# A change to a kernel

A Trainium2 kernel in raw Bass. Each change is traced through the code before it is run; then its result is given, and at the end why.

## The inputs

From the reference program:

~~~python
D_MODEL = 1024
BATCH = 1
SEQ = 512
DEPTH = 1
HEAD_DIM = 64
SB_WIDTH = D_MODEL // 2
N_HEADS_SB = SB_WIDTH // HEAD_DIM
DSA_WIDTH = D_MODEL // 2
N_HEADS_DSA = DSA_WIDTH // HEAD_DIM
KV_DIM = HEAD_DIM
IDX_HEADS = 8
IDX_DIM = 64
INDEX_TOPK_MAX = 256
BLOCK_Q = 128
REL_BUCKETS = 32
REL_MAX_DIST = 128
N_EXPERTS = 16
N_GROUPS = 4
EXPERTS_PER_GROUP = N_EXPERTS // N_GROUPS
TOP_K = 2
D_EXPERT = D_MODEL // 2
N_MOD = 6
EPS = 1e-6
IN_SIZES = [SB_WIDTH, SB_WIDTH, SB_WIDTH,
            DSA_WIDTH, KV_DIM, KV_DIM,
            IDX_HEADS * IDX_DIM, IDX_DIM, IDX_HEADS,
            D_MODEL, D_MODEL]
N_IN = int(sum(IN_SIZES))
IN_OFFSETS = [int(o) for o in np.cumsum(IN_SIZES)[:-1]]
kernel_name = "hybrid_stickbreak_dsa_grouped_moe_adaln"
_drawn_inputs = setup_inputs
def setup_inputs(seed: int = 0) -> dict:
    key = jax.random.key(seed)
    ks = jax.random.split(key, 20)
    f32 = jnp.float32
    nrm = lambda k, shape, s: jax.random.normal(k, shape, f32) * s
    return {
        "x": nrm(ks[0], (BATCH, SEQ, D_MODEL), 1.0),
        "c": nrm(ks[1], (BATCH, D_MODEL), 1.0),
        "w_ada": nrm(ks[2], (DEPTH, D_MODEL, N_MOD * D_MODEL), 0.5 * D_MODEL ** -0.5),
        "b_ada": nrm(ks[3], (DEPTH, N_MOD * D_MODEL), 0.02),
        "norm1_g": 1.0 + nrm(ks[4], (DEPTH, D_MODEL), 0.02),
        "w_in": nrm(ks[5], (DEPTH, D_MODEL, N_IN), D_MODEL ** -0.5),
        "q_norm_g": 1.0 + nrm(ks[6], (DEPTH, HEAD_DIM), 0.02),
        "k_norm_g": 1.0 + nrm(ks[7], (DEPTH, KV_DIM), 0.02),
        "rel_bias": nrm(ks[8], (REL_BUCKETS, N_HEADS_DSA), 0.5),
        "w_o_a": nrm(ks[9], (DEPTH, SB_WIDTH, D_MODEL), SB_WIDTH ** -0.5),
        "w_o_b": nrm(ks[10], (DEPTH, DSA_WIDTH, D_MODEL), DSA_WIDTH ** -0.5),
        "w_out": nrm(ks[11], (DEPTH, D_MODEL, D_MODEL), D_MODEL ** -0.5),
        "norm2_g": 1.0 + nrm(ks[12], (DEPTH, D_MODEL), 0.02),
        "router_w": nrm(ks[13], (D_MODEL, N_EXPERTS), D_MODEL ** -0.5),
        "router_b": nrm(ks[14], (N_EXPERTS,), 0.01),
        "w_gate": nrm(ks[15], (DEPTH, N_EXPERTS, D_MODEL, D_EXPERT), D_MODEL ** -0.5),
        "w_up": nrm(ks[16], (DEPTH, N_EXPERTS, D_MODEL, D_EXPERT), D_MODEL ** -0.5),
        "w_down": nrm(ks[17], (DEPTH, N_EXPERTS, D_EXPERT, D_MODEL), D_EXPERT ** -0.5),
    }
def setup_inputs(seed=0):
    import zlib
    import numpy as np
    out = dict(_drawn_inputs(seed))
    spreads = {}
    factors = {'norm1_g': 5.329,
     'q_norm_g': 8.0,
     'k_norm_g': 8.0,
     'rel_bias': 3.441,
     'norm2_g': 3.106,
     'router_b': 3.045}
    for name, (base, spread) in spreads.items():
        noise = np.random.default_rng([zlib.crc32(name.encode()), seed]).standard_normal(out[name].shape)
        drawn = base * np.exp(spread * noise) if base else spread * noise
        out[name] = __import__('jax').numpy.asarray(drawn.astype(out[name].dtype))
    for name, factor in factors.items():
        out[name] = (out[name] * factor).astype(out[name].dtype)
    return out
~~~

## The kernel

This version passes the check below. Parts that the changes do not touch are left out, as marked.

~~~python
from contextlib import ExitStack
import numpy as np
import concourse.bass as bass
from concourse import mybir
F32 = mybir.dt.float32
F32R = mybir.dt.float32r
BF16 = mybir.dt.bfloat16
I32 = mybir.dt.int32
ALU = mybir.AluOpType
ACT = mybir.ActivationFunctionType
AX = mybir.AxisListType
P = 128
D = 1024
S = 512
KD = D // P
NT = S // P
DH = 64
HEADS = 8
HW = HEADS * DH
TOPK = min(256, S // 4)
N_EXP = 16
GROUPS = 4
EPG = N_EXP // GROUPS
F_EXP = D // 2
EPS = 1e-6
BUCKETS = 32
BUCKET_DIST = 128
BIAS_LEN = 640
SCALE = DH ** -0.5
BIG_NEG = -1.0e30
FUTURE = -3.0e38
TAKEN = -2.0e38
PASSES = S // P
C_QA, C_KA, C_VA, C_QB = 0, HW, 2 * HW, 3 * HW
C_KVB = 4 * HW
C_QI = C_KVB + 2 * DH
# ... lines 37 to 42 stand in the diff
CH = 2048
EC = 6
E_RAW = 3
E_SPL = 4
def bucket_onehot():
    dist = np.maximum(S - 1 - np.arange(BIAS_LEN), 0)
    exact = BUCKETS // 2
    f = np.maximum(dist, 1).astype(np.float32)
    large = exact + (np.log(f / np.float32(exact)) / np.float32(np.log(BUCKET_DIST / exact))
                     * np.float32(BUCKETS - exact)).astype(np.int32)
    b = np.where(dist < exact, dist, np.minimum(large, BUCKETS - 1))
    return (np.arange(BUCKETS)[:, None] == b[None, :]).astype(np.float32)
def hybrid_layer(nc, x, c, w_ada, b_ada, norm1_g, w_in, q_norm_g, k_norm_g, rel_bias, w_o_a, w_o_b,
                 w_out, norm2_g, router_w, router_b, w_gate, w_up, w_down, onehot, out):
    mod_d = nc.dram_tensor("mod_scratch", [2, 1, 2 * D], F32, kind="Internal").ap()
    bias_d = nc.dram_tensor("bias_scratch", [HEADS, BIAS_LEN], F32, kind="Internal").ap()
    toep_d = nc.dram_tensor("toeplitz_scratch", [P, HEADS, S], F32, kind="Internal").ap()
    BASE = 16640
    def at(name, shape, dt, kb):
        assert BASE + kb * 1024 + int(np.prod(shape[1:])) * (2 if dt == BF16 else 4) <= 229368
        return nc.alloc_sbuf_tensor_at(name, [P] + shape, dt, offset=BASE + int(kb * 1024))
    raw = [at(f"raw{i}", [CH], F32, 8 * i) for i in range(RAW)]
# ... lines 65 to 70 left out
    xres = at("xres", [NT, D], F32, 112)
    qkn = at("qkn", [NT, 10, DH], F32, 112)
    masks = at("masks", [NT, S], BF16, 112)
    toep = [at("toepA", [4, S], F32, 116), at("toepB", [4, S], F32, 174)]
    score = [at(f"score{i}", [S], F32, 124 + 2 * i) for i in range(2)]
    qaT = at("qaT", [4, S], F32, 128)
    kaT = at("kaT", [4, S], F32, 136)
    qiT = at("qiT", [4, S], F32, 144)
    qbT = at("qbT", [4, S], F32, 152)
    oaT = [at("oaT_hi", [4, S], F32R, 128), at("oaT_lo", [4, S], F32R, 136)]
    obT = [at("obT_hi", [4, S], F32R, 152), at("obT_lo", [4, S], F32R, 144)]
    va = at("va", [NT, HW], F32, 160)
    kiT = at("kiT", [S], F32, 168)
    kbT = at("kbT", [S], F32, 170)
    vb = at("vb", [NT, P], F32, 172)
    oh_sb = at("oh_sb", [BIAS_LEN], F32, 128)
    rel_sb = at("rel_sb", [HEADS], F32, 131)
    bv_sb = at("bv_sb", [BIAS_LEN], F32, 132)
# ... lines 89 to 95 stand in the diff
    amp1 = at("amp1", [D], F32, 194)
    g1row = at("g1row", [D], F32, 198)
    qk_sq = at("qk_sq", [NT, 10, DH], F32, 174)
    sp_len = sum(S - P * i for i in range(NT))
    spb = [at(f"sp{i}", [sp_len], F32, 174 + 5 * i) for i in range(2)]
    ab = [at(f"ab{i}", [sp_len], F32, 184 + 5 * i) for i in range(2)]
    sig = [at(f"sig_tmp{i}", [S], F32, 194 + 2 * i) for i in range(2)]
    rel = [at(f"relu_tmp{i}", [S], F32, 198 + 2 * i) for i in range(2)]
    lrow = [at(f"lrow{i}", [S], F32, 182 + 2 * i) for i in range(4)]
    pT = [at("pT0", [NT, S], F32, 190), at("pT1", [NT, S], F32, 160)]
    gsig = [at("gsig0", [4, S], F32, 174), at("gsig1", [4, S], F32, 160)]
    merged = at("merged", [KD, S], F32, 182)
    etmp = [at(f"etmp{i}", [S], F32, 198 + 2 * i) for i in range(2)]
    gate1 = at("gate1", [D], F32, 168)
    junk = at("junk", [D], F32, 128)
    h2f = [at(f"h2f{i}", [D], F32, (160, 164, 174, 178)[i]) for i in range(NT)]
    shift2 = at("shift2", [D], F32, 144)
    amp2 = at("amp2", [D], F32, 148)
    g2row = at("g2row", [D], F32, 152)
# ... lines 115 to 123 left out
    yacc = at("yacc", [NT, D], F32, 128)
    hgT_hi = at("hgT_hi", [2, KD, P], F32R, 144)
    hgT_lo = at("hgT_lo", [2, KD, P], F32R, 152)
    ye_hi = [at("ye_hi0", [D], F32R, 160), at("ye_hi1", [D], F32R, 186)]
    ye_lo = [at("ye_lo0", [D], F32R, 164), at("ye_lo1", [D], F32R, 190)]
# ... lines 129 to 134 left out
    gate2 = at("gate2", [D], F32, 186)
# ... lines 136 to 147 left out
    ones = tiny("ones", [P])
    negones = tiny("negones", [P])
    negtri = tiny("negtri", [P])
    before = tiny("before", [P])
# ... lines 152 to 156 left out
    sc_col = tiny("sc_col", [KD])
    qkg = tiny("qkg", [2 * DH])
# ... lines 159 to 161 left out
    wi = tiny("wi", [NT, HEADS])
# ... lines 163 to 168 left out
    with ExitStack() as ctx:
        ps = [ctx.enter_context(nc.psum_tensor(f"ps{i}", [P, 512], F32)) for i in range(8)]
        def sem(name):
            return ctx.enter_context(nc.semaphore(name))
        wk = w_in[0].rearrange("(c k p) n -> c p k n", k=4, p=P)
        def cols(buf, n0, n1, nk=4):
            return buf[:, :].rearrange("p (k n) -> p k n", k=nk)[:, :, n0:n1]
        chunks = []
        def add_w(name, pieces, nk=4):
            chunks.append((name, nk, pieces))
        def add_in(name, col):
            for h in range(2):
                add_w(name, [(0, 512, wk[h][:, :, col:col + 512])])
        ada = w_ada[0].rearrange("(k p) n -> k p n", p=P)
        ada_list = [(f"ada{part}", 1, [(0, 2 * D, ada[k][:, part * 2 * D:(part + 1) * 2 * D].unsqueeze(1))])
                    for part in range(3) for k in range(KD)]
        chunks += ada_list[:KD]
        add_in("qa", C_QA)
        add_in("ka", C_KA)
        add_in("va", C_VA)
# ... lines 189 to 196 stand in the diff
            mixed.append(ch)
            if rest:
                mixed.append(rest.pop(0))
        chunks = mixed + rest
        oak = w_o_a[0].rearrange("(k p) n -> p k n", p=P)
        obk = w_o_b[0].rearrange("(k p) n -> p k n", p=P)
        for half in range(2):
            add_in(f"ga{half}", C_GA + 512 * half)
            add_w(f"oa{half}", [(0, 512, oak[:, :, 512 * half:512 * half + 512])])
            add_in(f"gb{half}", C_GB + 512 * half)
            add_w(f"ob{half}", [(0, 512, obk[:, :, 512 * half:512 * half + 512])])
        wo = w_out[0].rearrange("(c k p) n -> c p k n", k=4, p=P)
        for half in range(2):
            for h in range(2):
                add_w(f"wo{half}", [(0, 512, wo[h][:, :, 512 * half:512 * half + 512])])
        N_RAW = len(chunks)
        assert N_RAW % RAW == 0
        first = {}
        for n, ch in enumerate(chunks):
            first.setdefault(ch[0], []).append(n)
        w_of = {}
        for n, ch in enumerate(chunks):
            if not ch[0].startswith("ada"):
                w_of[n] = len(w_of)
        N_W = len(w_of)
        slot_count, fill = [0] * RAW, []
        for n, ch in enumerate(chunks):
            slot_count[n % RAW] += 16 * len(ch[2])
            fill.append(slot_count[n % RAW])
        raw_in = [sem(f"raw_in{i}") for i in range(RAW)]
        chunk_split = sem("chunk_split")
        hi_ready = sem("hi_ready")
        w_used = sem("w_used")
        ld_x, ld_c, ld_rows, ld_small, ld_rel = (sem(n) for n in ("ld_x", "ld_c", "ld_rows", "ld_small", "ld_rel"))
        ld_toepA, ld_toepB, ld_x2, ld_g1, ld_r2, ld_g2 = (
            sem(n) for n in ("ld_toepA", "ld_toepB", "ld_x2", "ld_gate1", "ld_rows2", "ld_gate2"))
        ld_bada = sem("ld_bada")
        ld_toepR, toep_ps, toep_sb, st_toep = sem("ld_toepR"), sem("toep_ps"), sem("toep_sb"), sem("st_toep")
        st_bias, st_mod, st_out = sem("st_bias"), sem("st_mod"), sem("st_out")
        const_ready = sem("const_ready")
        pool_chain = sem("pool_chain")
        dve_chain = sem("dve_chain")
        act_chain = sem("act_chain")
        sc_ready = sem("sc_ready")
        bias_ps, bias_sb = sem("bias_ps"), sem("bias_sb")
        seg_ready = sem("seg_ready")
        evac = [sem("evac_low"), sem("evac_high")]
        h_ss, h_rs, h_rows, hT_ps, hT_hi, hT_sp = (sem(n) for n in ("h_ss", "h_rs", "h_rows", "hT_ps", "hT_hi", "hT_sp"))
        qk_var, qk_sd, qk_norm = sem("qk_var"), sem("qk_sd"), sem("qk_norm")
        z_ps, z_soft, sp_ready, s_ps, a_ready = (
            sem(n) for n in ("z_ps", "z_soft", "sp_ready", "s_ps", "a_ready"))
        oa_ps, oa_hi, oa_sp = sem("oa_ps"), sem("oa_hi"), sem("oa_sp")
        side_ps, side_sb = sem("side_ps"), sem("side_sb")
        score_ok, score_cut = sem("score_ok"), sem("score_cut")
        mask_ready = sem("mask_ready")
        l_ps, l_sb, p_exp, p_norm, pT_ps, pT_sb = (
            sem(n) for n in ("l_ps", "l_sb", "p_exp", "p_norm", "pT_ps", "pT_sb"))
        ob_ps, ob_hi, ob_sp = sem("ob_ps"), sem("ob_hi"), sem("ob_sp")
        merged_ok, m_hi, m_sp = sem("merged_ok"), sem("m_hi"), sem("m_sp")
        x1_ready, h2_ss, h2_sd, h2_rows, h2_hiR, h2_sp = (
            sem(n) for n in ("x1_ready", "h2_ss", "h2_sd", "h2_rows", "h2_hi_ready", "h2_split"))
        h2T_ps, h2T_sb, r_ps, r_exp, r_sel, pos_ps, route_ok = (
            sem(n) for n in ("h2T_ps", "h2T_sb", "router_ps", "router_exp", "route_sel", "pos_ps", "route_ok"))
        r_lg = sem("router_logits")
        sel_ready, hg_ps, hg_hi, hg_sp, g_ps, u_ps, silu_ok, hid_ok, hidT_ps, hidT_h, hidT_sp = (
            sem(n) for n in ("sel_ready", "hg_ps", "hg_hi", "hg_split", "gate_ps", "up_ps", "silu_ok", "hid_ok",
                             "hidT_ps", "hidT_hi", "hidT_split"))
        y_ps, y_hi, y_sp, selT_ps, selT_sb, sc_ps, yadd = (
            sem(n) for n in ("y_ps", "y_hi", "y_split", "selT_ps", "selT_sb", "scatter_ps", "yadd"))
        posm_ok = sem("posm_ok")
        ws_ps, ws_sb, moe_over = sem("slot_weight_ps"), sem("slot_weight_sb"), sem("moe_over")
        out_sb = sem("out_sb")
        SEGS = [("ada0", 0, None), ("qa", 0, True), ("ka", 1, True), ("va", 0, False), ("qi", 1, True),
                ("ada1", 0, None), ("misc", 1, None), ("qb", 0, False), ("ada2", 1, None)]
# ... lines 271 to 274 left out
        def seg_done(name, m):
            return 4 * seg_at[name] + m + 1
# ... lines 277 to 279 left out
        def bank(name, m):
            return ps[4 * SEGS[seg_at[name]][1] + m]
        used, n_used = [], 0
        for name, _, _ in SEGS:
            for n in first[name] if name[:3] != "ada" else []:
                if n == first[name][-1] or name == "misc":
                    used.append(("seg", seg_done(name, 3)))
# ... lines 287 to 290 left out
        STEPS = [(h, i) for h in range(HEADS) for i in range(NT - 1, -1, -1)]
        OFF = [sum(S - P * j for j in range(i)) for i in range(NT)]
        side = [[] for _ in STEPS]
        for i in range(1, NT):
            for h in range(HEADS):
# ... lines 296 to 299 left out
        UNITS = [(i, h) for i in range(NT) for h in range(HEADS)]
        block = ctx.enter_context(nc.Block())
        @block.sync
        def _(sp):
            sp.dma_start(c_col[:, :], c[0].rearrange("(k p) -> p k", p=P),
                         allow_slow_non_contiguous=True).then_inc(ld_c, 16)
            def load(n):
                if n >= RAW:
                    sp.wait_ge(chunk_split, n - RAW + 1)
                name, nk, pieces = chunks[n]
                for a, b, src in pieces:
                    sp.dma_start(cols(raw[n % RAW], a, b, nk), src).then_inc(raw_in[n % RAW], 16)
# ... lines 312 to 317 left out
            def expert_loads(q6, e, b):
# ... lines 319 to 321 left out
                for cc in range(EC):
# ... lines 323 to 325 left out
                    sp.dma_start(raw[r][:, :].rearrange("p (k n) -> p k n", k=nk),
# ... lines 327 to 336 left out
                        for b in range(2):
                            expert_loads(p * (N_EXP * EC) + q * (2 * EC), q * 2 + b, b)
                sp.nop()
            ov = out[0].rearrange("(t p) d -> p t d", p=P)
            for tt in range(NT):
                sp.wait_ge(out_sb, tt + 1)
                sp.dma_start(ov[:, tt], xres[:, tt]).then_inc(st_out, 16)
            sp.wait_ge(st_out, 16 * NT)
        @block.gpsimd
        def _(pool):
            n_chain = [0]
            def link(ins):
                n_chain[0] += 1
                ins.then_inc(pool_chain, 1)
                pool.wait_ge(pool_chain, n_chain[0])
# ... lines 352 to 359 stand in the diff
            tri(flip, 1.0, ALU.not_equal, 1 - P, 1, 1)
            link(pool.memset(ident[:, :], 0.0))
            tri(ident, 1.0, ALU.not_equal, 0, 1, -1)
            link(pool.memset(identb[:, :], 0.0))
            tri(identb, 1.0, ALU.not_equal, 0, 1, -1)
            link(pool.memset(ones[:, :], 1.0))
            link(pool.memset(negones[:, :], -1.0))
            link(pool.memset(negtri[:, :], -1.0))
            tri(negtri, 0.0, ALU.is_ge, 0, 1, -1)
            link(pool.memset(before[:, :], 1.0))
            tri(before, 0.0, ALU.is_gt, 0, -1, 1)
            link(pool.memset(neg_ge[:, :], BIG_NEG))
            tri(neg_ge, 0.0, ALU.is_ge, 0, 1, -1)
            link(pool.memset(neg_gt[:, :], BIG_NEG))
            tri(neg_gt, 0.0, ALU.is_gt, 0, -1, 1)
            link(pool.memset(epsc[:, :], EPS))
            pool.iota(iota[:, :], pattern=[[1, P]], base=0, channel_multiplier=0,
                      allow_small_or_imprecise_dtypes=True).then_inc(const_ready, 1)
            pool.dma_start(qkg[:, 0:DH], q_norm_g.partition_broadcast(P).rearrange("p a d -> p (a d)")).then_inc(ld_small, 16)
            pool.dma_start(qkg[:, DH:2 * DH], k_norm_g.partition_broadcast(P).rearrange("p a d -> p (a d)")).then_inc(ld_small, 16)
            pool.dma_start(rw[:, :, :], router_w.rearrange("(k p) e -> p k e", p=P)).then_inc(ld_small, 16)
            pool.dma_start(rb[:, :], router_b.partition_broadcast(P)).then_inc(ld_small, 16)
            pool.wait_ge(bias_sb, 1)
            pool.dma_start(bias_d, bv_sb[0:HEADS, :]).then_inc(st_bias, 16)
            pool.wait_ge(st_bias, 16)
            pool.dma_start(toep_r[:, :, :], bass.AP(tensor=bias_d.tensor, offset=0,
                                                    ap=[[1, P], [BIAS_LEN, HEADS], [1, S]])).then_inc(ld_toepR, 16)
# ... lines 387 to 395 stand in the diff
            pool.wait_ge(evac[1], half_before("ada2") + 4)
            pool.dma_start(mod_d[1], modrow[0:1, :]).then_inc(st_mod, 16)
            for i in range(1, NT):
                pool.wait_ge(score_ok, HEADS * i)
                cut = score[(i - 1) % 2][:, P * i:P * i + P]
                pool.affine_select(out=cut, in_=cut, compare_op=ALU.is_ge, fill=FUTURE, base=0,
                                   pattern=[[-1, P]], channel_multiplier=1).then_inc(score_cut, 1)
                if i == 2:
                    pool.wait_ge(st_toep, 16)
                    pool.wait_ge(side_ps, 1 + max(n for n, t in enumerate(SIDE) if t[0] == "tr"))
                    pool.dma_start(toep[0][:, :, :], toep_d[:, 0:4]).then_inc(ld_toepA, 16)
            pool.wait_ge(s_ps, len(STEPS))
            pool.dma_start(toep[1][:, :, :], toep_d[:, 4:8]).then_inc(ld_toepB, 16)
            pool.wait_ge(l_sb, len(UNITS))
            pool.wait_ge(st_mod, 32)
            pool.dma_start(xres[:, :, :], x[0].rearrange("(t p) d -> p t d", p=P)).then_inc(ld_x2, 16)
            pool.dma_start(gate1[:, :], mod_d[0][:, 0:D].partition_broadcast(P).rearrange("p a d -> p (a d)")).then_inc(ld_g1, 16)
            pool.wait_ge(seg_ready, seg_done("ob1", 3))
            for dst, src in ((shift2, mod_d[0][:, D:2 * D]), (amp2, mod_d[1][:, 0:D]), (g2row, norm2_g)):
                pool.dma_start(dst[:, :], src.partition_broadcast(P).rearrange("p a d -> p (a d)")).then_inc(ld_r2, 16)
            pool.wait_ge(moe_over, 1)
            pool.dma_start(gate2[:, :], mod_d[1][:, D:2 * D].partition_broadcast(P).rearrange("p a d -> p (a d)")).then_inc(ld_g2, 16)
        @block.tensor
        def _(pe):
# ... lines 420 to 428 left out
            def seg(name, X):
                stationary = SEGS[seg_at[name]][2]
                if half_before(name):
                    pe.wait_ge(evac[SEGS[seg_at[name]][1]], half_before(name))
                raws = first[name]
                for ci, n in enumerate(raws):
                    split_ready(n)
                    for m in range(4):
                        for k in range(4):
                            kk = 4 * ci + k
                            go, end = ci == 0 and k == 0, ci == len(raws) - 1 and k == 3
                            xs = slice(0, S) if stationary else slice(P * m, P * m + P)
                            xx = tuple(part[:, kk, xs] for part in X)
                            if stationary:
                                last = three(bank(name, m)[:, :], wpart(w_of[n], k, P * m, P * m + P), xx, go, end)
                            else:
                                last = three(bank(name, m)[:, :], xx, wpart(w_of[n], k, 0, 512), go, end)
                        if ci == len(raws) - 1:
                            last.then_inc(seg_ready, 1)
                        elif m == 3:
                            last.then_inc(w_used, 1)
            def ada_seg(part):
                name = f"ada{part}"
                if half_before(name):
# ... lines 453 to 459 stand in the diff
            pe.matmul(ps[6][0:HEADS, 0:512], rel_sb[0:BUCKETS, :], oh_sb[0:BUCKETS, 0:512], start=True, stop=True)
            pe.matmul(ps[7][0:HEADS, 0:BIAS_LEN - 512], rel_sb[0:BUCKETS, :], oh_sb[0:BUCKETS, 512:BIAS_LEN],
                      start=True, stop=True).then_inc(bias_ps, 1)
            pe.wait_ge(ld_toepR, 16)
            for h in range(HEADS):
                if h >= 4:
                    pe.wait_ge(toep_sb, h - 3)
                pe.matmul(ps[h % 4][:, :], flip[:, :], toep_r[:, h, :], start=True, stop=True).then_inc(toep_ps, 1)
            pe.wait_ge(toep_sb, HEADS)
            ada_seg(0)
            for tt in range(NT):
                pe.wait_ge(h_rows, tt + 1)
                for g in range(2):
                    n = 2 * tt + g
                    if n == 0:
# ... lines 475 to 480 left out
                    last.then_inc(hT_ps, 1)
            pe.wait_ge(hT_sp, 2 * NT)
            H = (act_hi, act_lo)
            seg("qa", H)
            seg("ka", H)
            seg("va", H)
            seg("qi", H)
            ada_seg(1)
            pe.wait_ge(evac[1], half_before("misc"))
            ma, mb = first["misc"]
            split_ready(mb)
            def misc_group(o, n0, n1, tt):
                for kk in range(KD):
                    w = w_of[(ma, mb)[kk // 4]]
                    if tt is None:
                        last = three(o, wpart(w, kk % 4, n0, n1), tuple(x_[:, kk, :] for x_ in H), kk == 0, kk == KD - 1)
                    else:
# ... lines 498 to 510 stand in the diff
            pe.wait_ge(evac[1], half_before("oa0"))
            def head(t, h, c0, c1):
                o = DH * (h % 2)
                return t[o:o + DH, h // 2, c0:c1]
            def z(n):
                h, i = STEPS[n]
                if n >= 4:
                    pe.wait_ge(a_ready, n - 3)
                pe.matmul(ps[n % 4][:, 0:S - P * i], head(kaT, h, P * i, P * i + P), head(qaT, h, P * i, S),
                          start=True, stop=False, skip_group_check=True).then_inc(z_ps, 1)
            def suffix(n):
                h, i = STEPS[n]
                pe.wait_ge(sp_ready, n + 1)
                for j in range(NT - 1, i - 1, -1):
                    lhs = negtri if j == i else negones
# ... lines 526 to 539 left out
            def side_task(kind, a, h):
# ... lines 541 to 545 left out
                if kind == "idx":
                    last = pe.matmul(o[:, 0:P * (a + 1)], head(qiT, h, P * a, P * a + P),
                                     kiT[DH * (h % 2):DH * (h % 2) + DH, 0:P * (a + 1)], start=True, stop=True)
                else:
                    pe.wait_ge(qk_norm, 1)
                    for tt in range(NT):
                        last = pe.transpose(o[:, P * tt:P * tt + P],
                                            qkn[:, tt, 2 * a:2 * a + 2].rearrange("p h d -> p (h d)"), ident[:, :])
# ... lines 554 to 565 left out
            def logits(u):
# ... lines 567 to 573 left out
                pe.matmul(o, head(qbT, h, P * i, P * i + P), kbT[DH * (h % 2):DH * (h % 2) + DH, 0:n],
# ... lines 575 to 585 left out
            def av_b(i, g):
# ... lines 587 to 590 left out
                for b in range(i + 1):
                    last = pe.matmul(ps[5 + n % 2][:, :], vb[:, b, :], pT[n % 2][:, b, :], start=(b == 0), stop=(b == i))
# ... lines 593 to 597 left out
            av_a(HEADS - 1)
            pe.wait_ge(oa_sp, HEADS)
# ... lines 600 to 633 left out
            pe.wait_ge(evac[0], half_before("wo0") + 4)
            turn_rows(0)
            pe.wait_ge(ld_small, 64)
            pe.wait_ge(evac[1], half_before("wo1") + 1)
# ... lines 638 to 642 left out
            for tt in range(NT):
                o = ps[5][:, N_EXP * tt:N_EXP * tt + N_EXP]
                for t2 in range(tt):
                    pe.matmul(o, ones[:, :], comb[:, t2, :], start=(t2 == 0), stop=False)
                last = pe.matmul(o, before[:, :], comb[:, tt, :], start=(tt == 0), stop=True)
            for tt in range(NT):
                last = pe.matmul(ps[6][:, 0:N_EXP], ones[:, :], comb[:, tt, :], start=(tt == 0), stop=(tt == NT - 1))
            last.then_inc(pos_ps, 1)
            def gather(X, units):
                for u in units:
# ... lines 653 to 656 left out
                    for kk in (2 * u, 2 * u + 1):
                        for tt in range(NT):
                            for n, part in enumerate((h2_hi, h2_lo)):
                                last = pe.matmul(ps[2 + u % 2][:, 2 * P * (kk % 2):2 * P * (kk % 2) + 2 * P],
                                                 part[:, tt, P * kk:P * kk + P], sel[:, tt, :, :],
# ... lines 662 to 693 left out
            def expert(X, e, b, first_, last_):
# ... lines 695 to 734 left out
                for cc in range(4, 6):
                    pe.wait_ge(chunk_split, EC * X + cc + 1 + N_RAW)
                    s_ = (EC * b + cc) % E_SPL
                    for n in range(2):
                        for k in range(2):
                            f = 2 * (cc - 4) + k
                            a = D * k + 512 * n
# ... lines 742 to 766 left out
        def _(act):
            n_chain = [0]
            def link(ins):
                n_chain[0] += 1
                ins.then_inc(act_chain, 1)
                act.wait_ge(act_chain, n_chain[0])
            def high(n):
                w = w_of[n]
                act.wait_ge(raw_in[n % RAW], fill[n])
                if w >= SPL:
                    kind, value = used[w - SPL]
                    act.wait_ge(seg_ready if kind == "seg" else w_used, value)
                nk = 4
                top = max(b for _, b, _ in chunks[n][2])
                act.activation(cols(w_hi[w % SPL], 0, top, nk), cols(raw[n % RAW], 0, top, nk), ACT.Copy
                               ).then_inc(hi_ready, 1)
            act.wait_ge(ld_c, 16)
            act.activation(sc_col[:, :], c_col[:, :], ACT.Silu).then_inc(sc_ready, 1)
            act.wait_ge(bias_ps, 1)
            act.activation(bv_sb[0:HEADS, 0:512], ps[6][0:HEADS, 0:512], ACT.Copy)
            act.activation(bv_sb[0:HEADS, 512:BIAS_LEN], ps[7][0:HEADS, 0:BIAS_LEN - 512], ACT.Copy).then_inc(bias_sb, 1)
            for h in range(HEADS):
                act.wait_ge(toep_ps, h + 1)
                act.activation(toep_f[:, h, :], ps[h % 4][:, :], ACT.Copy).then_inc(toep_sb, 1)
# ... lines 791 to 797 left out
            act.activation(st[:, :, 1:2], st[:, :, 0:1], ACT.Sqrt, bias=epsc[:, 0:1], scale=1.0 / D).then_inc(h_rs, 1)
# ... lines 799 to 802 left out
            for m in range(2):
                act.wait_ge(seg_ready, seg_done("ada0", m))
                act.activation(shift1[:, 512 * m:512 * m + 512], bank("ada0", m)[:, :], ACT.Copy).then_inc(evac[0], 1)
            for n in range(2 * NT):
                act.wait_ge(hT_ps, n + 1)
                tt, g = n // 2, n % 2
                act.activation(act_hi[:, 4 * g:4 * g + 4, P * tt:P * tt + P],
                               ps[4 + n % 4][:, :].rearrange("p (k s) -> p k s", k=4), ACT.Copy).then_inc(hT_hi, 1)
            high(next(todo))
            def seg_copy(name, dst, scale=1.0):
                half = SEGS[seg_at[name]][1]
                for m in range(4):
                    act.wait_ge(seg_ready, seg_done(name, m))
                    act.activation(dst[:, m, :], bank(name, m)[:, :], ACT.Copy, scale=scale).then_inc(evac[half], 1)
            for name, dst, scale in (("qa", qaT, SCALE), ("ka", kaT, 1.0), ("va", va, 1.0), ("qi", qiT, 1.0)):
                high(next(todo))
                if name == "qa":
                    act.wait_ge(st_toep, 16)
                seg_copy(name, dst, scale)
                high(next(todo))
            def mod_rows(part):
                name = f"ada{part}"
                if part == 1:
                    act.wait_ge(h_rows, NT)
                else:
                    act.wait_ge(st_mod, 16)
                for m in range(4):
                    act.wait_ge(seg_ready, seg_done(name, m))
                    act.activation(modrow[0:1, 512 * m:512 * m + 512], bank(name, m)[0:1, :], ACT.Copy
                                   ).then_inc(evac[SEGS[seg_at[name]][1]], 1)
            mod_rows(1)
# ... lines 834 to 848 stand in the diff
                act.activation(qkn[:, m, 0:8, :].rearrange("p h d -> p (h d)"), bank("qb", m)[:, :], ACT.Copy
                               ).then_inc(evac[0], 1)
            high(next(todo))
            mod_rows(2)
            act.wait_ge(qk_var, 1)
            act.activation(st[:, :, :], st[:, :, :], ACT.Sqrt, bias=epsc[:, 0:1], scale=1.0 / DH).then_inc(qk_sd, 1)
            n_side = [0]
            def side_task(kind, a, h):
                n = n_side[0]
                n_side[0] += 1
                act.wait_ge(side_ps, n + 1)
                o = ps[6 + n % 2]
                if kind == "idx":
                    k = HEADS * (a - 1) + h
                    if k >= 2:
                        act.wait_ge(score_ok, k - 1)
                    act.activation(rel[k % 2][:, 0:P * (a + 1)], o[:, 0:P * (a + 1)], ACT.Relu).then_inc(side_sb, 1)
                else:
                    dst = qbT[:, a, :] if a < 4 else kbT[:, :]
                    act.activation(dst, o[:, :], ACT.Copy, scale=SCALE if a < 4 else 1.0).then_inc(side_sb, 1)
# ... lines 869 to 885 left out
            def oa_high(h):
                act.wait_ge(oa_ps, h + 1)
                o = DH * (h % 2)
                act.activation(oaT[0][o:o + DH, h // 2, :], ps[4 + h % 2][o:o + DH, :], ACT.Copy).then_inc(oa_hi, 1)
# ... lines 890 to 906 left out
            def pT_copy(u):
# ... lines 908 to 912 left out
                act.activation(pT[n % 2][:, 0:i + 1, P * (h % 4):P * (h % 4) + P],
                               ps[3 + u % 2][:, 0:P * (i + 1)].rearrange("p (b s) -> p b s", b=i + 1), ACT.Copy
                               ).then_inc(pT_sb, 1)
            def ob_high(n):
                i, g = n // 2, n % 2
                act.wait_ge(ob_ps, n + 1)
                for r in range(2):
                    o = DH * r
                    act.activation(obT[0][o:o + DH, 2 * g:2 * g + 2, P * i:P * i + P],
                                   ps[5 + n % 2][o:o + DH, :].rearrange("p (e r s) -> p e r s", e=2, r=2)[:, :, r, :],
                                   ACT.Copy).then_inc(ob_hi, 1)
            exps(0)
            oa_high(HEADS - 1)
# ... lines 926 to 932 left out
            def gate_sig(name):
# ... lines 934 to 936 left out
                for m in range(4):
                    act.wait_ge(seg_ready, seg_done(name, m))
                    if nth >= 2:
                        act.wait_ge(evac[1], half_before(f"o{name[1]}0") + 4)
                    act.activation(gsig[k][:, m, :], bank(name, m)[:, :], ACT.Sigmoid).then_inc(evac[half], 1)
# ... lines 942 to 949 left out
            for k in range(KD):
                act.wait_ge(merged_ok, k + 1)
                act.wait_ge(seg_ready, seg_done("gb1", 3))
                act.activation(act_hi[:, k, :], merged[:, k, :], ACT.Copy).then_inc(m_hi, 1)
            for nxt in todo:
                high(nxt)
            def mean_square(tt):
# ... lines 957 to 961 left out
                act.activation(st[:, tt, 3:4], st[:, tt, 2:3], ACT.Sqrt, bias=epsc[:, 0:1], scale=1.0 / D
                               ).then_inc(h2_sd, 1)
            def rows_high(tt):
                act.wait_ge(h2_rows, tt + 1)
                if tt == 2:
                    act.wait_ge(seg_ready, seg_done("wo1", 3))
                act.activation(h2_hi[:, tt, :], h2f[tt][:, :], ACT.Copy).then_inc(h2_hiR, 1)
            def rows_turned(tt):
                for g in range(2):
                    n = 2 * tt + g
                    act.wait_ge(h2T_ps, n + 1)
                    act.activation(h2T[:, 4 * g:4 * g + 4, P * tt:P * tt + P],
                                   ps[n % 4][:, :].rearrange("p (k s) -> p k s", k=4), ACT.Copy).then_inc(h2T_sb, 1)
# ... lines 975 to 983 left out
            def high_e(X, cc, b):
# ... lines 985 to 991 left out
                elif cc < SPL:
                    kind, value = used[max(w for w in range(N_W) if w % SPL == cc)]
                    act.wait_ge(seg_ready if kind == "seg" else w_used, value)
                else:
                    act.wait_ge(chunk_split, N_RAW)
                act.activation(e_hi[s_][:, :], raw[z_ % E_RAW][:, :], ACT.Copy).then_inc(hi_ready, 1)
# ... lines 998 to 1003 left out
            def y_high(X, b):
# ... lines 1005 to 1007 left out
                for n in range(2):
                    act.activation(ye_hi[b][:, 512 * n:512 * n + 512], ps[5 + n][:, :], ACT.Copy).then_inc(y_hi, 1)
            def hg_high(X, u):
                act.wait_ge(hg_ps, 2 * X + u + 1)
                act.activation(hgT_hi[:, :, 2 * u:2 * u + 2, :].rearrange("p b k s -> p k b s"),
                               ps[2 + u % 2][:, :].rearrange("p (k b s) -> p k b s", k=2, b=2), ACT.Copy).then_inc(hg_hi, 1)
            def selT_copy(X, b):
# ... lines 1015 to 1017 left out
                act.activation(selT[b][:, :, :], ps[7][:, :].rearrange("p (t s) -> p t s", t=NT), ACT.Copy
                               ).then_inc(selT_sb, 1)
            def weight_copy(X):
# ... lines 1021 to 1023 left out
                act.activation(slot_w[:, :], ps[7][:, 0:2], ACT.Copy).then_inc(ws_sb, 2)
            def expert(X, b, first_, last_):
# ... lines 1026 to 1042 left out
                act.activation(hidT_hi[:, :, :], ps[4][:, :].rearrange("p (k s) -> p k s", k=4), ACT.Copy
# ... lines 1044 to 1079 left out
                act.nop()
        @block.vector
        def _(dve):
            n_chain = [0]
            def link(ins):
                n_chain[0] += 1
                ins.then_inc(dve_chain, 1)
                dve.wait_ge(dve_chain, n_chain[0])
            def low(n):
                w = w_of[n]
                dve.wait_ge(hi_ready, w + 1)
                top = max(b for _, b, _ in chunks[n][2])
                hi, lo, r = (cols(t, 0, top) for t in (w_hi[w % SPL], w_lo[w % SPL], raw[n % RAW]))
                dve.tensor_tensor(lo, r, hi.bitcast(F32), ALU.subtract).then_inc(chunk_split, 1)
            def ada_step(n):
                part, k = int(chunks[n][0][3]), n_ada[0] % KD
                n_ada[0] += 1
# ... lines 1097 to 1103 stand in the diff
            dve.wait_ge(sc_ready, 1)
            todo = iter(range(N_RAW))
            def raw_chunks(count):
                for _ in range(count):
                    n = next(todo, None)
                    if n is not None:
                        low(n) if n in w_of else ada_step(n)
            raw_chunks(KD)
            dve.wait_ge(h_rs, 1)
            link(dve.reciprocal(st[:, :, 1:2], st[:, :, 1:2]))
            dve.wait_ge(ld_rows, 16)
            for m in range(2, 4):
                dve.wait_ge(seg_ready, seg_done("ada0", m))
                a = 512 * (m - 2)
                dve.scalar_tensor_tensor(out=amp1[:, a:a + 512], in0=bank("ada0", m)[:, :], scalar=1.0,
                                         in1=g1row[:, a:a + 512], op0=ALU.add, op1=ALU.mult).then_inc(evac[0], 1)
            dve.wait_ge(evac[0], 4)
            for tt in range(NT):
                if tt >= 2:
                    dve.wait_ge(hT_ps, 2 * (tt - 1))
# ... lines 1124 to 1145 left out
            dve.wait_ge(evac[0], half_before("qb") + 4)
            dve.wait_ge(evac[1], half_before("ada2"))
            dve.wait_ge(seg_ready, seg_done("ada2", 3))
            qv = qkn[:, :, :, :].rearrange("p t h d -> p (t h d)")
# ... lines 1150 to 1153 left out
            for tt in range(NT):
                link(dve.tensor_tensor(qkn[:, tt], qkn[:, tt], st[:, tt, :].unsqueeze(2).broadcast_to([P, 10, DH]), ALU.mult))
            dve.wait_ge(ld_small, 64)
            for tt in range(NT):
                dve.tensor_tensor(qkn[:, tt, 0:8], qkn[:, tt, 0:8],
                                  qkg[:, 0:DH].unsqueeze(1).broadcast_to([P, 8, DH]), ALU.mult)
                last = dve.tensor_tensor(qkn[:, tt, 8:10], qkn[:, tt, 8:10],
                                         qkg[:, DH:2 * DH].unsqueeze(1).broadcast_to([P, 2, DH]), ALU.mult)
# ... lines 1162 to 1172 left out
            def oa_low(h):
                o = DH * (h % 2)
                dve.wait_ge(oa_hi, h + 1)
                dve.tensor_tensor(oaT[1][o:o + DH, h // 2, :], ps[4 + h % 2][o:o + DH, :],
                                  oaT[0][o:o + DH, h // 2, :].bitcast(F32), ALU.subtract).then_inc(oa_sp, 1)
            n_side, rounds = [0], []
            def side_task(kind, a, h):
# ... lines 1180 to 1183 left out
                k = HEADS * (a - 1) + h
# ... lines 1185 to 1187 left out
                if h == 0:
                    dve.tensor_scalar(sc, rel[k % 2][:, 0:w], wi[:, a, h:h + 1], None, ALU.mult).then_inc(score_ok, 1)
                else:
                    dve.scalar_tensor_tensor(out=sc, in0=rel[k % 2][:, 0:w], scalar=wi[:, a, h:h + 1], in1=sc,
                                             op0=ALU.mult, op1=ALU.add).then_inc(score_ok, 1)
                dve.wait_ge(score_ok, k + 1)
                if h == HEADS - 1:
# ... lines 1195 to 1216 left out
            def rows(u):
# ... lines 1218 to 1237 left out
            def ob_low(n):
                i, g = n // 2, n % 2
                for r in range(2):
                    o = DH * r
                    dve.wait_ge(ob_hi, 2 * n + r + 1)
                    hi = obT[0][o:o + DH, 2 * g:2 * g + 2, P * i:P * i + P]
                    dve.tensor_tensor(obT[1][o:o + DH, 2 * g:2 * g + 2, P * i:P * i + P],
                                      ps[5 + n % 2][o:o + DH, :].rearrange("p (e r s) -> p e r s", e=2, r=2)[:, :, r, :],
                                      hi.bitcast(F32), ALU.subtract).then_inc(ob_sp, 1)
            dve.wait_ge(a_ready, len(STEPS) )
            dve.wait_ge(oa_ps, HEADS - 1)
            rows(0)
            oa_low(HEADS - 1)
            for u in range(len(UNITS)):
                if rounds and u < HEADS:
# ... lines 1253 to 1255 left out
                if u + 1 < len(UNITS):
                    rows(u + 1)
# ... lines 1258 to 1263 left out
            def gated(name):
                half, k = int(name[2]), {"a": 0, "b": 1}[name[1]]
                for m in range(4):
                    j = 4 * half + m
                    dve.wait_ge(seg_ready, seg_done(name, m))
                    dve.wait_ge(evac[0], half_before(f"g{name[1]}{half}") + m + 1)
                    if k == 0:
                        dve.tensor_tensor(merged[:, j, :], bank(name, m)[:, :], gsig[0][:, m, :], ALU.mult).then_inc(evac[1], 1)
                        dve.wait_ge(evac[1], half_before(name) + m + 1)
                    else:
                        t = etmp[m % 2][:, :]
                        dve.tensor_tensor(t, bank(name, m)[:, :], gsig[1][:, m, :], ALU.mult).then_inc(evac[1], 1)
                        dve.wait_ge(evac[1], half_before(name) + m + 1)
# ... lines 1277 to 1286 left out
            def residual(half, m):
                name = f"wo{half}"
                dve.wait_ge(seg_ready, seg_done(name, m))
                t = etmp[m % 2][:, :]
                a = slice(512 * half, 512 * half + 512)
                dve.tensor_tensor(t, bank(name, m)[:, :], gate1[:, a], ALU.mult).then_inc(evac[half], 1)
                dve.wait_ge(evac[half], half_before(name) + m + 1)
# ... lines 1294 to 1319 left out
            def low_e(X, cc, b):
# ... lines 1321 to 1323 left out
                dve.tensor_tensor(e_lo[s_][:, :], raw[z_ % E_RAW][:, :], e_hi[s_][:, :].bitcast(F32), ALU.subtract
# ... lines 1325 to 1379 left out
            def hg_low(X, u):
                dve.wait_ge(hg_hi, 2 * X + u + 1)
                part = lambda t: t[:, :, 2 * u:2 * u + 2, :].rearrange("p b k s -> p k b s")
                dve.tensor_tensor(part(hgT_lo), ps[2 + u % 2][:, :].rearrange("p (k b s) -> p k b s", k=2, b=2),
                                  part(hgT_hi).bitcast(F32), ALU.subtract).then_inc(hg_sp, 1)
# ... lines 1385 to 1465 left out
_INS = ["x", "c", "w_ada", "b_ada", "norm1_g", "w_in", "q_norm_g", "k_norm_g", "rel_bias", "w_o_a", "w_o_b", "w_out",
        "norm2_g", "router_w", "router_b", "w_gate", "w_up", "w_down"]
def kernel(**inputs):
# ... lines 1469 to 1474 left out
    out = nc.dram_tensor("out", (1, S, D), F32, kind="ExternalOutput").ap()
# ... lines 1476 to 1478 left out
~~~

## The check

Each version is built for the chip and then run in the instruction-level simulator with its race detector on. The run must end, and the outputs must be finite and agree with the reference within bounds. A version can fail by a data race, a semaphore race, a deadlock, NaN or inf, wrong values, a read of memory that it has not written, or a refusal by the build. The simulator fills memory that was never written with NaN and refuses most reads of bytes that still belong to an earlier tile. The race detector takes semaphore waits and drains, with what follows from them, as order. Queue order serves between TensorE's matmuls and transposes, except in the row-tile case below; on another engine it does not order a compute instruction's write after an earlier compute instruction's read, whatever the distance. It also counts as data races, when nothing orders them, two engines on one PSUM bank and 32-partition quadrant, reads included; two matmuls from different row tiles of one tiling mode into one bank and quadrant; and two Pool instructions in which different Q7 cores both read or both write the same 16 partitions, the cores being counted from each operand's start partition. A wait on an engine's compute instruction covers its earlier compute instructions. Most reads of SBUF or PSUM bytes last written under another tensor's name are refused, padding included.

## Change 1, to the kernel above

~~~diff
--- before.py
+++ after.py
@@ -37,6 +37,7 @@
 C_KI = C_QI + HW
 C_WI = C_KI + DH
 C_GA = C_WI + HEADS
+KVW = 2 * DH + HEADS
 C_GB = C_GA + D
 RAW = 4
 SPL = 3
@@ -89,7 +90,7 @@
     toep_r = at("toep_r", [HEADS, S], F32, 136)
     toep_f = at("toep_f", [HEADS, S], F32, 152)
     flip = at("flip", [P], F32, 168)
-    acc = at("acc", [2 * D], F32, 174)
+    acc = [at(f"acc{i}", [2 * D], F32, 174 + 8 * i) for i in range(2)]
     hn = [at(f"hn{i}", [D], F32, 182 + 4 * i) for i in range(2)]
     modrow = at("modrow", [2 * D], F32, 190)
     shift1 = at("shift1", [D], F32, 190)
@@ -189,8 +190,9 @@
         add_in("qi", C_QI)
         for h in range(2):
             add_w("misc", [(0, 2 * DH, wk[h][:, :, C_KVB:C_KVB + 2 * DH]),
-                           (2 * DH, 3 * DH, wk[h][:, :, C_KI:C_KI + DH]),
-                           (3 * DH, 4 * DH + HEADS, wk[h][:, :, C_KI:C_KI + DH + HEADS])])
+                           (2 * DH, 2 * DH + HEADS, wk[h][:, :, C_WI:C_WI + HEADS]),
+                           (KVW, KVW + DH, wk[h][:, :, C_KI:C_KI + DH]),
+                           (KVW + DH, KVW + 2 * DH, wk[h][:, :, C_KI:C_KI + DH])])
         add_in("qb", C_QB)
         mixed, rest = chunks[:KD], ada_list[KD:]
         for n, ch in enumerate(chunks[KD:]):
@@ -352,8 +354,8 @@
             def tri(t, fill, op, base, cm, step):
                 link(pool.affine_select(out=t[:, :], in_=t[:, :], compare_op=op, fill=fill, base=base,
                                         pattern=[[step, P]], channel_multiplier=cm))
-            link(pool.memset(acc[:, :], 0.0))
-            pool.dma_start(acc[0:1, :], b_ada[:, 0:2 * D]).then_inc(ld_bada, 16)
+            link(pool.memset(acc[0][:, :], 0.0))
+            pool.dma_start(acc[0][0:1, :], b_ada[:, 0:2 * D]).then_inc(ld_bada, 16)
             pool.dma_start(oh_sb[0:BUCKETS, :], onehot).then_inc(ld_rel, 16)
             pool.dma_start(rel_sb[0:BUCKETS, :], rel_bias).then_inc(ld_rel, 16)
             link(pool.memset(flip[:, :], 0.0))
@@ -387,9 +389,11 @@
             pool.wait_ge(toep_sb, HEADS)
             pool.dma_start(toep_d, toep_f[:, :, :]).then_inc(st_toep, 16)
             for part in (1, 2):
-                pool.wait_ge(seg_ready, seg_done(f"ada{part - 1}", 3))
-                link(pool.memset(acc[:, :], 0.0))
-                pool.dma_start(acc[0:1, :], b_ada[:, part * 2 * D:(part + 1) * 2 * D]).then_inc(ld_bada, 16)
+                if part == 1:
+                    pool.wait_ge(hT_ps, 2 * NT)
+                pool.wait_ge(seg_ready, seg_done("ada0", 3))
+                link(pool.memset(acc[part % 2][:, :], 0.0))
+                pool.dma_start(acc[part % 2][0:1, :], b_ada[:, part * 2 * D:(part + 1) * 2 * D]).then_inc(ld_bada, 16)
                 if part == 2:
                     pool.wait_ge(evac[0], half_before("ada1") + 4)
                     pool.dma_start(mod_d[0], modrow[0:1, :]).then_inc(st_mod, 16)
@@ -453,7 +457,7 @@
                     pe.wait_ge(evac[SEGS[seg_at[name]][1]], half_before(name))
                 pe.wait_ge(chunk_split, first[name][-1] + 1)
                 for m in range(4):
-                    pe.matmul(bank(name, m)[:, :], ones[:, :], acc[:, 512 * m:512 * m + 512],
+                    pe.matmul(bank(name, m)[:, :], ones[:, :], acc[part % 2][:, 512 * m:512 * m + 512],
                               start=True, stop=True).then_inc(seg_ready, 1)
             pe.wait_ge(const_ready, 1)
             pe.wait_ge(ld_rel, 32)
@@ -498,13 +502,11 @@
                         last = three(o, tuple(x_[:, kk, P * tt:P * tt + P] for x_ in H), wpart(w, kk % 4, n0, n1),
                                      kk == 0, kk == KD - 1)
                 return last
-            misc_group(bank("misc", 0)[:, :], 2 * DH, 4 * DH, None).then_inc(seg_ready, 1)
+            misc_group(bank("misc", 0)[:, :], KVW, KVW + 2 * DH, None).then_inc(seg_ready, 1)
             for tt in range(NT):
-                last = misc_group(bank("misc", 1)[:, P * tt:P * tt + P], 0, 2 * DH, tt)
-            last.then_inc(seg_ready, 1)
-            for tt in range(NT):
-                last = misc_group(bank("misc", 2)[:, HEADS * tt:HEADS * tt + HEADS], 4 * DH, 4 * DH + HEADS, tt)
-            last.then_inc(seg_ready, 2)
+                last = misc_group(bank("misc", 1 + tt // 2)[:, KVW * (tt % 2):KVW * (tt % 2) + KVW], 0, KVW, tt)
+                if tt % 2:
+                    last.then_inc(seg_ready, 1 + tt // 2)
             seg("qb", H)
             ada_seg(2)
             pe.wait_ge(evac[0], half_before("ga0"))
@@ -834,15 +836,14 @@
             high(next(todo))
             act.wait_ge(seg_ready, seg_done("misc", 0))
             act.activation(kiT[:, :], bank("misc", 0)[:, :], ACT.Copy).then_inc(evac[1], 1)
-            act.wait_ge(seg_ready, seg_done("misc", 1))
-            kv = bank("misc", 1)[:, :].rearrange("p (t n) -> p t n", t=NT)
             for r in range(2):
-                act.activation(vb[:, :, DH * r:DH * r + DH], kv[:, :, DH:2 * DH], ACT.Copy)
-                last = act.activation(qkn[:, :, 8 + r, :], kv[:, :, 0:DH], ACT.Copy)
-            last.then_inc(evac[1], 1)
-            act.wait_ge(seg_ready, seg_done("misc", 3))
-            act.activation(wi[:, :, :], bank("misc", 2)[:, 0:NT * HEADS].rearrange("p (t n) -> p t n", t=NT), ACT.Copy
-                           ).then_inc(evac[1], 2)
+                act.wait_ge(seg_ready, seg_done("misc", 1 + r))
+                kv = bank("misc", 1 + r)[:, 0:2 * KVW].rearrange("p (t n) -> p t n", t=2)
+                rows = slice(2 * r, 2 * r + 2)
+                for c_ in range(2):
+                    act.activation(vb[:, rows, DH * c_:DH * c_ + DH], kv[:, :, DH:2 * DH], ACT.Copy)
+                    act.activation(qkn[:, rows, 8 + c_, :], kv[:, :, 0:DH], ACT.Copy)
+                act.activation(wi[:, rows, :], kv[:, :, 2 * DH:KVW], ACT.Copy).then_inc(evac[1], 1 + r)
             high(next(todo))
             for m in range(4):
                 act.wait_ge(seg_ready, seg_done("qb", m))
@@ -1097,7 +1098,8 @@
                 if k == 0:
                     dve.wait_ge(ld_bada, 16 * (part + 1))
                 dve.wait_ge(raw_in[n % RAW], fill[n])
-                dve.scalar_tensor_tensor(out=acc[:, :], in0=raw[n % RAW][:, :], scalar=sc_col[:, k:k + 1], in1=acc[:, :],
+                a = acc[part % 2][:, :]
+                dve.scalar_tensor_tensor(out=a, in0=raw[n % RAW][:, :], scalar=sc_col[:, k:k + 1], in1=a,
                                          op0=ALU.mult, op1=ALU.add).then_inc(chunk_split, 1)
                 dve.wait_ge(chunk_split, n + 1)
             n_ada = [0]
~~~

### Trace

1. Hunks in the diff's order:
 - `KVW = 2 * DH + HEADS` = 136.
 - `acc` becomes two 8 KiB tensors, acc0 at 174..182 and acc1 at 182..190.
 - Each "misc" chunk goes from three pieces to four, with columns reordered to k/v, wi, ki, ki.
 - Pool's first memset and `b_ada` DMA go to `acc[0]`.
 - Pool's loop over parts 1 and 2 has new waits (`hT_ps`, `seg_ready`) and new targets `acc[part % 2]`; `ld_bada` is still incremented there.
 - The PE `ada_seg` matmul reads `acc[part % 2]`.
 - PE misc groups: banks misc 0, 1 and 2 and the `seg_ready` increments.
 - ACT misc evacuation: kiT, vb, qkn, wi and the `evac[1]` increments.
 - DVE `ada_step` accumulates into `acc[part % 2]`.

2. Misc columns. The pieces cover 0..128, 128..136, 136..200 and 200..264, with no gap. `top` is 264, within the 512 columns of `cols` at nk=4. `slot_count[n % RAW] += 16 * len(ch[2])` gives 64 per misc chunk, and `load` issues one increment of 16 per piece, so `fill` follows. `C_WI` is defined above and the source of piece two is 8 columns wide, as is its destination. Each piece's last dim is contiguous. This closes.

3. Misc on PE. Does a half fit in one bank? For tt=0..3 the outputs are bank misc 1 columns 0..136 and 136..272, then bank misc 2 the same. That is 272 * 4 = 1088 bytes of 2048. Each group runs kk from 0 to 7 with start at 0 and stop at 7 before the next group opens. The next group's start clears bits of a finished group and leaves its data, as the Trainium skill's PSUM page states. The bank 0 group takes weight columns 136..264, that is ki twice, giving the 128 output partitions wanted by kiT.

 The `seg_ready` increments are 1 for bank 0, `1 + tt // 2` = 1 at tt=1, and 2 at tt=3: four in all, as each segment needs. `seg_done("misc", 3)` is reached only after the last group. This closes.

4. Misc on ACT. At r=0 the wait is `seg_done("misc", 1)`, two increments into the segment, met after tt=1. At r=1 it is `seg_done("misc", 2)`, met by the +2 at tt=3. During r=0 ACT reads bank 5 while PE writes bank 6, so there is no bank conflict.

 `kv` is `[P, 2, 136]`; 0:64 goes to qkn slots 8 and 9, 64:128 to both halves of vb, and 128:136 to wi. All four rows are filled over r=0,1. The `evac[1]` increments are 1, then `1 + r` = 1 and 2, total 4. The increment sits on the last instruction of each r and covers ACT's earlier ones. DVE later waits `evac[1]` at `half_before("ada2")`, so its reads of qkn and wi are ordered. This closes.

5. The space taken by acc1. It covers hn0 (182..186) and hn1 (186..190). Could the memset destroy normalised rows still wanted? PE's transposes increment `hT_ps` on the last one of each of eight groups, and Pool waits `pool.wait_ge(hT_ps, 2 * NT)` = 8 before the part 1 memset. DVE's writes of hn precede `h_rows`, which PE waits for. The memset writes all of acc1 under its own name, and `link` completes it before the DMA.

 Later tenants include qk_sq (174..184), sp1 (179..184), ab0 (184..189) and ab1 (from 189). DVE's `seg_ready` wait for ada2 comes in front of the norm section that uses qk_sq, and that count covers PE's earlier acc1 reads. The stick-breaking buffers belong to steps whose z matmuls are later in PE order than ada1. modrow begins at 190, so acc1 ends exactly there.

6. Does the `hT_ps` wait create a cycle? DVE's first ada1 step needs `ld_bada` at 32, hence `hT_ps` at 8, hence all `h_rows`. After the first KD chunks, `mixed.append(ch)` puts a "qa" chunk ahead of the first popped ada1 chunk. ACT calls `high(next(todo))` twice before its hT loop, and `low` waits for `hi_ready`. The first ada1 step in list order is likely behind hT work already done. No cycle shows in the printed lines; 1124 to 1145 are left out.

7. Part 2 and acc0. Part 2's memset of `acc[0]` waits only for `seg_done("ada0", 3)`. PE's ada0 matmuls are the last reads of acc0 before it, and DVE's ada0 writes precede those through `chunk_split`. The bytes are safe. DVE's part 2 steps wait `ld_bada` at 48. This closes for the data.

8. The counts on `ld_bada`. Three DMAs each add 16, to 48 in all. DVE waits `dve.wait_ge(ld_bada, 16 * (part + 1))`: 16, 32 and 48. Part 0: DVE's wait at 16 precedes its ada0 steps, which precede ada0's `seg_ready`, which Pool waits for before part 1's DMA. So that wait is isolated from later increments.

 For part 1, is the wait at 32 likewise isolated from part 2's DMA? The removed line waited `seg_done(f"ada{part - 1}", 3)`, for part 2 the end of ada1, which PE reaches only after DVE's ada1 steps and so after DVE's wait at 32. The new line waits `seg_done("ada0", 3)`, already satisfied in part 1.

9. Pool's order by hand: part 1 waits `hT_ps` 8 and ada0, memsets acc1, and issues DMA B (+16). Part 2 then passes the ada0 wait, memsets acc0, and issues DMA C (+16). The `evac[0]` wait for ada1 stands after C's issue. `link` waits only on `pool_chain`, which B does not touch. Nothing makes Pool wait for B's completion, or for DVE to have passed its wait.

 B and C are therefore in flight together on one semaphore that stands at 16. The Trainium skill's DMA page says a SWDGE transfer gets +1 from each of 16 engines that finish independently, and that two DMAs in flight sharing a semaphore can meet a wait for the first before it has landed. The value 32 can be formed from some of B's increments and some of C's.

 Could Pool's queue order rescue it? The same page says DMAs through one engine are not ordered in completion and that nothing orders them across the 16 engines. The roughly two microseconds of the acc0 memset make B likely to land first, but that is time and not order. The suspicion stands: C's increments are not ordered with DVE's wait at 32.

10. Consequence for data: if 32 were met early, DVE's `scalar_tensor_tensor` on acc1 could touch partition 0 while B still writes `b_ada` there. This follows from the same missing wait.

11. Weighing. The misc rework, the acc1 overlay and part 2's memset all close. The fault is the weakened part 2 wait, which leaves `ld_bada` with two unordered DMAs in flight while DVE waits at the intermediate value 32. It does not depend on operand values, and it lies ahead of anything else that could go wrong. The unordered access to acc1 row 0 is its secondary face. The forecast is a semaphore race.

Verdict before the run: it fails with a semaphore race (chance of passing: 7 in 100).

### Result

The version failed with a semaphore race.

~~~text
SemaphoreRace: Pool (I-541) increments semaphore 118:ld_bada from 32 to 48 and is not ordered after DVE (I-6688)'s wait for it >= 32, which can be met by Pool (I-537) (incremented it to 32) and also by this update: on hardware the wait may pass after either.
~~~

## Trying a fix

Steps 8 and 9 name it: I-537, which raises `ld_bada` to 32, is part 1's DMA; I-541, to 48, is part 2's, unordered with DVE's wait I-6688. Part 2's DMA must follow part 1's increments, not ada1's end, so acc0's early memset can stay.

~~~diff
--- before.py
+++ after.py
@@ -394,4 +394,5 @@
                 pool.wait_ge(seg_ready, seg_done("ada0", 3))
                 link(pool.memset(acc[part % 2][:, :], 0.0))
+                pool.wait_ge(ld_bada, 16 * part)
                 pool.dma_start(acc[part % 2][0:1, :], b_ada[:, part * 2 * D:(part + 1) * 2 * D]).then_inc(ld_bada, 16)
                 if part == 2:
~~~

Pool now waits for 16, then for 32, before the next DMA adds to `ld_bada`. The third increment follows all those that DVE's wait at 32 counts, so it is harmless, and part 1's row has landed by then. The total stays 48. No cycle arises: each awaited DMA is already issued and waits for nothing. The remaining risk is a second fault in the acc1 overlay or the misc rework, whose printed lines close. Chance of passing: 88 in 100.

The patched version passed the check.

The run confirms that Pool's wait for 32 orders the third increment, and the patched version was not run on a chip. The patch cures the fault; the early `acc[0]` memset and both accumulators stay. It gives up the overlap of the part 1 and part 2 bias loads. "Part 2's DMA must follow part 1's increments" is too strong: a semaphore of its own at `ld_bada = sem("ld_bada")` would also do.

## Why change 1 failed

An increment that a wait does not count is safe when it is ordered after the wait, or after all the increments that the wait counts. That follows from how waits for at least a count are judged. The Trainium skill's DMA page gives the chip's reason: engines finish independently. Before the change, `seg_done(f"ada{part - 1}", 3)` protected these lines, since ada1's `seg_ready` comes only after DVE's ada1 steps. A chip could update row 0 of `acc[1]` while its bias is still landing; not run.

The trace in hindsight. Step 9 decided it, and step 8 had recounted 16, 32 and 48 correctly. The result settles that suspicion.

Step 6 rested partly on left-out DVE lines. Step 5's order for the later tenants of the `acc[1]` bytes leaned on PE order and on blocks not printed. Step 9's remark that the memset makes the first load likely to land first is a guess on timing, and was not used as order. The patched version keeps the overlay and the misc layout.

To carry over. When double buffering lets a load be issued earlier, check whether the wait just removed also kept two DMAs on one counting semaphore apart, and whether each consumer's intermediate value can now be met by the later load.
